# A change to a kernel

A Trainium2 kernel in Tile for eight cores. Each change is traced through the code before it is run; then its result is given, and at the end why.

## The inputs

From the reference program:

~~~python
D_MODEL = 1024
BATCH = 1
SEQ = 1024
DEPTH = 1
CHUNK = 64
A_HEADS = 8
A_KV_HEADS = 2
A_HEAD_DIM = 64
A_GROUP = A_HEADS // A_KV_HEADS
A_WINDOW = 128
A_WIN_CHUNKS = A_WINDOW // CHUNK
A_KEYS = A_WIN_CHUNKS * CHUNK
B_HEADS = 4
B_HEAD_DIM = 128
CONV_WIDTH = 4
PEER_HEADS = 8
N_KEYS = 128
N_EXPERTS = N_KEYS * N_KEYS
PEER_QUERY_DIM = 256
PEER_TOPK = 16
PEER_TOKEN_BLOCK = 128
LN_EPS = 1e-5
NORM_EPS = 1e-6
DN_ALPHA = (2 * DEPTH) ** 0.25
DN_BETA = (8 * DEPTH) ** -0.25
A_Q_W = A_HEADS * A_HEAD_DIM
A_KV_W = A_KV_HEADS * A_HEAD_DIM
B_W = B_HEADS * B_HEAD_DIM
MIX_WIDTH = A_Q_W + B_W
IN_WIDTHS = (A_Q_W, A_KV_W, A_KV_W, 3 * B_W, B_W, B_HEADS, B_HEADS)
IN_PROJ_W = sum(IN_WIDTHS)
IN_SPLITS = tuple(int(s) for s in np.cumsum(IN_WIDTHS)[:-1])
kernel_name = 'hybrid_swa_gdn_peer_deepnorm'
~~~

The reference program's inputs, by name, type and shape, before any split over the cores:

~~~text
x: bfloat16 [1, 1024, 1024]
ln_in_g: bfloat16 [1024]
ln_in_b: bfloat16 [1024]
w_in: bfloat16 [1, 1024, 2824]
conv_w: bfloat16 [1, 4, 1536]
a_sinks: bfloat16 [1, 8]
b_a_log: bfloat16 [1, 4]
b_dt_bias: bfloat16 [1, 4]
b_norm_w: bfloat16 [1, 128]
w_out: bfloat16 [1, 1024, 1024]
ln1_g: bfloat16 [1, 1024]
ln1_b: bfloat16 [1, 1024]
w_query: bfloat16 [1, 1024, 2048]
sub_keys: bfloat16 [1, 8, 2, 128, 128]
expert_u: bfloat16 [1, 16384, 1024]
expert_v: bfloat16 [1, 16384, 1024]
ln2_g: bfloat16 [1, 1024]
ln2_b: bfloat16 [1, 1024]
~~~

## The kernel

This version passes the check below. Parts that the changes do not touch are left out, as marked.

~~~python
import numpy as np
import ml_dtypes
import concourse.bass as bass
import concourse.tile as tile
from concourse import mybir
BF = mybir.dt.bfloat16
F16 = mybir.dt.float16
F32 = mybir.dt.float32
I32 = mybir.dt.int32
ACT = mybir.ActivationFunctionType
OP = mybir.AluOpType
AX = mybir.AxisListType
GROUPS = [list(range(8))]
ALPHA = 2.0 ** 0.25
LN_EPS = 1e-5
NORM_EPS = 1e-6
PAIRS = [(a, 16 // (a + 1)) for a in range(8)]
NCAND = sum(n for _, n in PAIRS) + 8
LEVELS = 6
def input_shard_spec():
    eight = ("core_a", "core_b", "hbm")
    return {"expert_u": (None, eight, None), "expert_v": (None, eight, None)}
def _tables():
# ... lines 24 to 64 left out
    mrow[0] = -30000.0
    idt = np.eye(128).astype(np.float16)
    idb = np.concatenate([np.eye(128), np.broadcast_to(np.repeat(np.arange(128), 2)[None, :], (128, 256))], axis=1).astype(ml_dtypes.bfloat16)
    return idt, idb, cb, off, cf, foff, ci, flag, mrow
def kernel(tc, ins, outs):
    nc = tc.nc
    V, S, G, T, D = nc.vector, nc.scalar, nc.gpsimd, nc.tensor, nc.sync
# ... lines 72 to 89 left out
    keep = tc.alloc_tile_pool(name="keep", bufs=1)
    ps = tc.alloc_tile_pool(name="ps", bufs=6, space=bass.MemoryType.PSUM)
    def pst(name, dt=F32, tag="p", n=512):
        return ps.tile([128, n if dt == F32 else 2 * n], dt, name=name, tag=tag, bufs={"p": 5, "q": 2, "w": 1}[tag])
    def fl(ap):
        return ap.rearrange("p a b -> p (a b)")
    uT = keep.tile([128, 16, 8, 128], BF, name="uT")
    hAll = keep.tile([128, 8, 8, 128], F16, name="hAll")
    wb = keep.tile([128, 8, 2056], BF, name="wb", tag="b1")
    wat = keep.tile([128, 8, 768], BF, name="wat", tag="b2")
    hT1 = keep.tile([128, 8, 128], F16, name="hT1")
    sel4 = keep.tile([128, 896], F16, name="sel4")
    idt = sel4[:, 384:512]
    idb = keep.tile([128, 384], BF, name="idb")
    identb = idb[:, 0:128]
    iota2 = idb[:, 128:384]
    mhalf = keep.tile([128, 16], F32, name="mhalf")
    one1 = keep.tile([128, 1], F32, name="one1")
    g2b = keep.tile([128, 2, 256], BF, name="g2b")
    epsl = keep.tile([128, 1], F32, name="epsl")
    G.memset(epsl[:], LN_EPS / ALPHA ** 2)
    skT = keep.tile([128, 16, 128], BF, name="skT")
    cf = keep.tile([128, cf_np.shape[1]], F32, name="cf")
    ci = keep.tile([128, 128], I32, name="ci")
    colv = keep.tile([128, 80], F32, name="colv")
    wt0 = keep.tile([128, 512], F16, name="wt0")
    V.memset(wt0[:], 0.5)
    G.memset(sel4[:], 0.0)
    G.memset(mhalf[:], -0.5)
    G.memset(one1[:], 1.0)
    eps6 = keep.tile([128, 1], F32, name="eps6")
    G.memset(eps6[:], NORM_EPS)
    w1 = tc.alloc_tile_pool(name="w1", bufs=1)
    wa = tc.alloc_tile_pool(name="wa", bufs=1)
    xo = wa.tile([128, 1024], BF, name="xo")
    xh = wa.tile([64, 1024], BF, name="xh")
    vecs = wa.tile([128, 128], BF, name="vecs")
# ... lines 127 to 136 left out
    flag = w1.tile([128, 1], F32, name="flag")
    mrow = w1.tile([128, 1], F32, name="mrow")
    msk = w1.tile([128, 8], F32, name="msk")
    D.dma_start(out=flag[:], in_=flag_d[bass.ds(pid, 1), :, :].rearrange("o p f -> (o p) f"))
    def wload(t, c0, c1, base):
        D.dma_start(out=t[:, :, c0 - base:c1 - base], in_=w_in[:, c0:c1].rearrange("(k p) c -> p k c", p=128))
    wload(wb, 1280, 1792, 768)
    wload(wb, 2816, 2824, 768)
    small = w1.tile([128, 16], BF, name="small")
    D.dma_start(out=small[:, 8:12], in_=ins["b_a_log"][0:1, :].to_broadcast([128, 4]))
    D.dma_start(out=small[:, 12:16], in_=ins["b_dt_bias"][0:1, :].to_broadcast([128, 4]))
    D.dma_start(out=cf[:], in_=cf_d[:, :])
    cb = w1.tile([128, cb_np.shape[1]], F16, name="cb")
# ... lines 150 to 152 left out
    wload(wat, 0, 768, 0)
    D.dma_start(out=small[:, 0:8], in_=ins["a_sinks"][0:1, :].to_broadcast([128, 8]))
    D.dma_start(out=mrow[:], in_=mrow_d[bass.ds(pid, 1), :, :].rearrange("o p f -> (o p) f"))
    wload(wb, 2304, 2816, 768)
    D.dma_start(out=cb[:, off["bias"]:], in_=cb_d[:, off["bias"]:])
    D.dma_start(out=msk[:], in_=msk_d[bass.ds(pid, 1), :, :].rearrange("o p f -> (o p) f"))
    nw = w1.tile([128, 128], BF, name="nw")
    D.dma_start(out=nw[:], in_=ins["b_norm_w"][0:1, :].to_broadcast([128, 128]))
    wo = w1.tile([128, 8, 1024], BF, name="wo")
    skn = w1.tile([128, 16, 128], BF, name="skn")
    D.dma_start(out=ci[:], in_=ci_d[:, :])
    D.dma_start(out=skn[:], in_=sk[:, :, :, :].rearrange("h p n c -> n (h p) c"))
    def uload(a, b):
        D.dma_start(out=uT[:, a:b, :, :].rearrange("p e k c -> p e (k c)"), in_=eu[128 * a:128 * b, :].rearrange("(e p) d -> p e d", p=128))
# ... lines 167 to 169 left out
    def C(k, a=0, n=128):
        return cb[:, off[k] + a:off[k] + a + n]
    def CF(k, a=0, n=128):
        return cf[:, foff[k] + a:foff[k] + a + n]
    def b4(ap, n=4):
        return ap.unsqueeze(1).to_broadcast([128, n, 128])
    def rsq(out, in_, eps, scale=1.0):
        n, m = out.shape[0], out.shape[1]
        V.tensor_scalar(out, in_, scale, eps, OP.mult, OP.add)
        V.reciprocal(out, out)
        S.activation(out, out, ACT.Sqrt)
    def stats(srcs, n, nm, pool, eps):
        st = pool.tile([n, len(srcs), 6], F32, name="st" + nm)
        mv = pool.tile([n, 2], F32, name="mv" + nm)
        rs = pool.tile([n, 1], F32, name="rs" + nm)
        nb = pool.tile([n, 1], F32, name="nb" + nm)
        for i in range(len(srcs)):
            V.bn_stats(st[:, i, :], srcs[i])
        V.bn_aggr(mv[:], fl(st[:]))
        rsq(rs[:], mv[:, 1:2], eps)
        V.scalar_tensor_tensor(nb[:], mv[:, 0:1], -1.0, rs[:], OP.mult, OP.mult)
        return mv, rs, nb
    ET = mybir.EngineType
    order = tc.manual_schedule(engines={ET.PE, ET.Activation, ET.DVE})
    order.__enter__()
    cp = (V.tensor_copy, S.copy)
    pwarm = pst("pwarm", tag="w")
    def warm(n):
        for _ in range(n):
            T.matmul(pwarm[:], wt0[:, 0:128], wt0[:], start=True, stop=True)
    def warms(n):
        for _ in range(n):
            T.matmul(pwarm[:, 0:128], wt0[:, 0:128], wt0[:, 0:128], start=True, stop=True)
    S.preload_act_table_set("sqrt_and_others")
    warm(8)
    xno = wa.tile([128, 1024], F16, name="xno")
    xnh = wa.tile([64, 1024], F16, name="xnh")
# ... lines 207 to 209 left out
    jk = wa.tile([64, 1024], BF, name="jk")
    sto = w1.tile([128, 2, 6], F32, name="sto")
    mvo = w1.tile([128, 2], F32, name="mvo")
    rso = w1.tile([128, 1], F32, name="rso")
    mvh = w1.tile([64, 4], F32, name="mvh")
# ... lines 215 to 223 left out
    dg = wa.tile([128, 12, 4, 128], BF, name="dg")
    BLK = [4, 5, 6, 7, 8, 9, 10, 11, 0, 1, 2, 3]
    def mkdg(b, eng):
        sc = colv[:, 32 + b:80:12].unsqueeze(2).to_broadcast([128, 4, 128])
        eng.tensor_tensor(dg[:, b, :, :], b4(identb), sc, OP.mult)
    S.preload_act_table_set("natural_log_exp_and_others")
    V.tensor_scalar(xno[:], xo[:], mvo[:, 0:1], rso[:], OP.subtract, OP.mult)
    V.tensor_scalar(xnh[:], xh[:], mvh[:, 1:2], mvh[:, 3:4], OP.add, OP.mult)
    hT = w1.tile([128, 8, 192], F16, name="hT")
    warm(2)
    for ks in (range(0, 5), range(5, 8)):
        ph = pst("ph", F16)
        b0_ = ks[0]
        for k in ks:
            T.transpose(ph[:, 192 * (k - b0_) + 64:192 * (k - b0_) + 192], xno[:, 128 * k:128 * (k + 1)], idt)
        for k in ks:
            T.transpose(ph[:, 192 * (k - b0_):192 * (k - b0_) + 64], xnh[:, 128 * k:128 * (k + 1)], sel4[0:64, 384:448])
        for k in ks:
            src = ph[:, 192 * (k - b0_):192 * (k - b0_) + 192]
            if k < 5:
                V.tensor_scalar(hT[:, k, :], src, colv[:, k:k + 1], colv[:, 8 + k:9 + k], OP.mult, OP.add)
            else:
                S.activation(hT[:, k, :], src, ACT.Identity, bias=colv[:, 8 + k:9 + k], scale=colv[:, k:k + 1])
# ... lines 247 to 250 left out
    xc = wa.tile([128, 12, 131], F16, name="xc")
    pcs = {}
    def chan(n, eng=None):
        if n % 2 == 0:
            pcs[n // 2] = pst("pc")
        pc = pcs[n // 2]
        b = n % 2
        c0 = 128 * BLK[n]
        for k in range(8):
            T.matmul(pc[:, 131 * b:131 * (b + 1)], wb[:, k, c0:c0 + 128], hT[:, k, 61:192], start=k == 0, stop=k == 7)
        if eng:
            eng(fl(xc[:, n - 1:n + 1, :]), pc[:, 0:262])
    qkv = w1.tile([128, 12, 128], F16, name="qkv")
    zs = w1.tile([128, 512], F16, name="zs")
    def conv(g, half=None):
        if half != 1:
            pcs["cv"] = pst("pcv")
        pcv = pcs["cv"]
        for b in range(4):
            if half is not None and b // 2 != half:
                continue
            s = 4 * g + b
            for tp in range(4):
                T.matmul(pcv[:, 128 * b:128 * (b + 1)], xc[:, s, tp:tp + 128], dg[:, BLK[s], tp, :], start=tp == 0, stop=tp == 3)
        if half != 0:
            S.activation(fl(qkv[:, BLK[4 * g]:BLK[4 * g] + 4, :]), pcv[:], ACT.Silu)
    eg = w1.tile([128, 16], F32, name="eg")
    decT = w1.tile([128, 4, 128], F16, name="decT")
    ab = w1.tile([128, 8], F32, name="ab")
    gt = w1.tile([128, 8, 4], F32, name="gt")
    eal = w1.tile([128, 4], F32, name="eal")
    beta = w1.tile([128, 4], F32, name="beta")
    nbeta = w1.tile([128, 4], F32, name="nbeta")
    gu = wa.tile([128, 4, 128], F32, name="gu")
    gg = gt[:, 4, :]
    sq = wa.tile([128, 8, 128], F16, name="sq")
    ssq = w1.tile([128, 8], F32, name="ssq")
    rq = w1.tile([128, 8], F32, name="rq")
    fac = w1.tile([128, 24], F32, name="fac")
    qk = w1.tile([128, 4, 4, 128], F16, name="qk", tag="t4")
    wk = w1.tile([128, 4, 2, 128], F16, name="wk")
    kd = w1.tile([128, 4, 128], F16, name="kd")
    qkT = w1.tile([128, 4, 4, 128], F16, name="qkT")
    dgl = w1.tile([128, 2, 4, 128], F16, name="dgl")
    qa = w1.tile([128, 8, 128], F16, name="qa")
    G.memset(qa[:], 0.0)
    mT = w1.tile([128, 4, 128], F16, name="mT")
    inT = w1.tile([128, 4, 128], F16, name="inT")
    cnT = w1.tile([128, LEVELS, 4, 128], F16, name="cnT", tag="t8")
    dT = w1.tile([128, 4, 128], F16, name="dTl")
    dn = w1.tile([128, 4, 128], F16, name="dnl")
    ka = w1.tile([128, 192], F16, name="ka")
    va0 = w1.tile([128, 128], F16, name="va0")
    kk = w1.tile([128, 2, 192], F16, name="kk")
    va1 = w1.tile([64, 128], F16, name="va1")
    def l2s(o):
        V.tensor_tensor(sq[:, o:o + 4, :], qkv[:, o:o + 4, :], qkv[:, o:o + 4, :], OP.mult)
    def l2(o):
        V.tensor_reduce(ssq[:, o:o + 4], sq[:, o:o + 4, :], AX.X, OP.add)
        if o:
            S.activation(rq[:, o:o + 4], ssq[:, o:o + 4], ACT.Ln, bias=eps6[:])
            S.activation(rq[:, o:o + 4], rq[:, o:o + 4], ACT.Exp, scale=-0.5)
        else:
            V.tensor_scalar(rq[:, o:o + 4], ssq[:, o:o + 4], NORM_EPS, None, OP.add)
            G.tensor_tensor(rq[:, o:o + 4], rq[:, o:o + 4], mhalf[:, 0:4], OP.pow)
    def scl(dst, o, f):
        V.tensor_tensor(dst, qkv[:, o:o + 4, :], f.unsqueeze(2).to_broadcast([128, 4, 128]), OP.mult)
    def tr4(n, eng):
        pt = pst("pt", F16)
        for h in range(4):
            T.transpose(pt[:, 128 * h:128 * (h + 1)], qk[:, n, h, :], idt)
        eng(fl(qkT[:, n, :, :]), pt[:, 0:512])
    S.activation(eal[:], small[:, 8:12], ACT.Exp)
    pab = pst("pab")
    for k in range(8):
        T.matmul(pab[:, 0:8], hT[:, k, 64:192], wb[:, k, 2048:2056], start=k == 0, stop=k == 7)
    chan(0)
    V.tensor_copy(ab[:], pab[:, 0:8])
    V.tensor_tensor(gt[:, 0, :], ab[:, 0:4], small[:, 12:16], OP.add)
    V.tensor_scalar(gt[:, 1, :], gt[:, 0, :], -1.0, None, OP.mult)
    V.tensor_tensor(gt[:, 1, :], gt[:, 1, :], gt[:, 0, :], OP.max)
    S.activation(gt[:, 5, :], ab[:, 4:8], ACT.Exp, scale=-1.0)
    S.activation(gt[:, 2, :], gt[:, 1, :], ACT.Exp, scale=-1.0)
    S.activation(gt[:, 2, :], gt[:, 2, :], ACT.Ln, bias=one1[:])
    S.preload_act_table_set("silu_and_others")
    chan(1, V.tensor_copy)
    chan(2)
    chan(3, V.tensor_copy)
    V.scalar_tensor_tensor(gt[:, 3, :], gt[:, 0, :], 0.0, gt[:, 2, :], OP.max, OP.add)
    V.scalar_tensor_tensor(gt[:, 4, :], gt[:, 3, :], -1.0, eal[:], OP.mult, OP.mult)
    for h in range(4):
        V.tensor_scalar(gu[:, h, :], CF("up"), gg[:, h:h + 1], None, OP.mult)
    conv(0)
    pg = pst("pg")
    T.matmul(pg[:, 0:4], CF("tri"), gg, start=True, stop=True)
    T.matmul(pg[:, 4:8], CF("up"), gg, start=True, stop=True)
    T.matmul(pg[:, 8:12], CF("cm", 0), gg, start=True, stop=True)
    T.matmul(pg[:, 12:16], CF("cm", 128), gg, start=True, stop=True)
    pd = pst("pd")
    for h in range(4):
        T.matmul(pd[:, 128 * h:128 * (h + 1)], gu[:, h, :], CF("tri"), start=True, stop=True)
    S.preload_act_table_set("natural_log_exp_and_others")
    l2s(4)
    l2(4)
    V.tensor_scalar(gt[:, 5, :], gt[:, 5, :], 1.0, None, OP.add)
    V.reciprocal(beta[:], gt[:, 5, :])
    V.tensor_scalar(nbeta[:], beta[:], -1.0, None, OP.mult)
    V.tensor_scalar(gt[:, 6, :], beta[:], 2.0, None, OP.mult)
    scl(qk[:, 2, :, :], 4, rq[:, 4:8])
    V.tensor_tensor(mT[:], b4(idt), gt[:, 6, :].unsqueeze(2).to_broadcast([128, 4, 128]), OP.mult)
    S.activation(eg[:], pg[:, 0:16], ACT.Exp)
    S.activation(fl(decT[:]), pd[:], ACT.Exp)
    chan(4)
    tr4(2, S.copy)
    pbb = pst("pbb")
    T.matmul(pbb[:], wt0[:, 0:128], fl(mT[:]), start=True, stop=True)
    chan(5, S.copy)
    V.tensor_tensor(qk[:, 3, :, :], pbb[:].rearrange("p (a b) -> p a b", a=4), decT[:], OP.mult)
    V.tensor_tensor(cnT[:, 0, :, :], qk[:, 3, :, :], b4(C("lv", 0)), OP.mult)
    pkk = pst("pkk")
    for h in range(4):
        T.matmul(pkk[:, 128 * h:128 * (h + 1)], qkT[:, 2, h, :], qkT[:, 2, h, :], start=True, stop=True)
    pk4 = pkk[:].rearrange("p (a b) -> p a b", a=4)
    V.tensor_tensor(dT[:], pk4, cnT[:, 0, :, :], OP.mult)
    V.tensor_tensor(dT[:], dT[:], b4(idt), OP.add)
    V.tensor_tensor(mT[:], pk4, qk[:, 3, :, :], OP.mult)
    chan(6)
    chan(7, S.copy)
    pt = pst("ptd", F16)
    for h in range(4):
        T.transpose(pt[:, 128 * h:128 * (h + 1)], dT[:, h, :], idt)
    V.tensor_copy(fl(dn[:]), pt[:, 0:512])
    V.tensor_tensor(cnT[:, 1, :, :], mT[:], b4(C("lv", 128)), OP.mult)
    V.tensor_tensor(fac[:, 12:16], rq[:, 4:8], beta[:], OP.mult)
    V.tensor_tensor(fac[:, 16:20], fac[:, 12:16], eg[:, 0:4], OP.mult)
    V.scalar_tensor_tensor(fac[:, 20:24], rq[:, 4:8], -1.0, eg[:, 4:8], OP.mult, OP.mult)
    S.preload_act_table_set("silu_and_others")
    chan(8)
    conv(1)
    G.tensor_tensor(kd[:], qkv[:, 4:8, :], fac[:, 20:24].unsqueeze(2).to_broadcast([128, 4, 128]), OP.mult)
    for c in range(2):
        G.tensor_tensor(dgl[:, c, :, :], b4(idt), eg[:, 8 + 4 * c:12 + 4 * c].unsqueeze(2).to_broadcast([128, 4, 128]), OP.mult)
    bia = C("bias", 0, 1536).rearrange("p (h e) -> p h e", h=8)
    G.tensor_scalar(bia[:, :, 0:64], bia[:, :, 0:64], mrow[:], None, OP.add)
    def f_qa(js):
        def f():
            if js[0] == 0:
                pcs["qa"] = pst("pq", tag="q")
            pq = pcs["qa"]
            for j in js:
                for k in range(8):
                    T.matmul(pq[:, 128 * j:128 * (j + 1)], wat[:, k, 128 * j:128 * (j + 1)], hT[:, k, 64:192], start=k == 0, stop=k == 7)
            if js[-1] == 3:
                S.activation(qa[0:64, 0:8:2, :], pq[0:64, :].rearrange("p (a b) -> p a b", a=4), ACT.Copy, scale=0.125)
                S.activation(qa[64:128, 1:8:2, :], pq[64:128, :].rearrange("p (a b) -> p a b", a=4), ACT.Copy, scale=0.125)
        return f
    def f_ka():
        pk = pst("pk", tag="q")
        for k in range(8):
            T.matmul(pk[:, 0:192], wat[:, k, 512:640], hT[:, k, :], start=k == 0, stop=k == 7)
        V.tensor_copy(ka[:], pk[:, 0:192])
    def f_va():
        pcs["va"] = pst("pva", tag="q")
        for k in range(8):
            T.matmul(pcs["va"][:, 0:128], hT[:, k, 0:128], wat[:, k, 640:768], start=k == 0, stop=k == 7)
        V.tensor_copy(va0[:], pcs["va"][:, 0:128])
    def f_vb():
        pvb = pst("pvb", tag="q")
        for k in range(8):
            T.matmul(pvb[0:64, 0:128], hT[:, k, 128:192], wat[:, k, 640:768], start=k == 0, stop=k == 7)
        V.tensor_copy(va1[:], pvb[0:64, 0:128])
    def f_z(n):
        if n == 0:
            pcs["z"] = pst("pz", tag="q")
        for k in range(4 * n, 4 * n + 4):
            T.matmul(pcs["z"][:], hT[:, k, 64:192], wb[:, k, 1536:2048], start=k == 0, stop=k == 7)
        if n:
            pass
    def f_wv(h0):
        for h in (h0, h0 + 1):
            S.activation(wk[:, h, 0, :], qkv[:, 8 + h, :], ACT.Copy, scale=nbeta[:, h:h + 1])
    def f_kbe():
        scl(wk[:, :, 1, :], 4, fac[:, 16:20])
    def f_q0():
        G.tensor_scalar(fac[:, 0:4], rq[:, 0:4], 128.0 ** -0.5, None, OP.mult)
        G.tensor_tensor(fac[:, 4:8], fac[:, 0:4], eg[:, 0:4], OP.mult)
        for n in range(2):
            G.tensor_tensor(qk[:, n, :, :], qkv[:, 0:4, :], fac[:, 4 * n:4 * n + 4].unsqueeze(2).to_broadcast([128, 4, 128]), OP.mult)
        G.tensor_tensor(inT[:], decT[:], b4(C("triT")), OP.mult)
    def f_cn(l):
        return lambda: V.tensor_tensor(cnT[:, l, :, :], mT[:], b4(C("lv", 128 * l)), OP.mult)
    fills = [[f_cn(2), lambda: chan(9, V.tensor_copy)], [f_cn(3), lambda: chan(10), lambda: chan(11, S.copy)],
             [lambda: conv(2, 0), f_cn(4)], [lambda: conv(2, 1), f_kbe],
             [f_qa((0,)), lambda: l2s(0), lambda: f_wv(0)], [f_qa((1,)), lambda: l2(0), lambda: f_wv(2)],
             [f_qa((2,)), f_cn(5), f_q0], [f_qa((3,))],
             [f_ka], [f_va]]
    cur = [(dT[:, 2 * g:2 * g + 2, :], dn[:, 2 * g:2 * g + 2, :]) for g in range(2)]
    for l in range(1, LEVELS):
        ys = []
        for g in range(2):
            py = pst("py")
            for h in range(2):
                T.matmul(py[:, 128 * h:128 * (h + 1)], cnT[:, l, 2 * g + h, :], cur[g][1][:, h, :], start=True, stop=g == 0)
                if g:
                    T.matmul(py[:, 128 * h:128 * (h + 1)], idt, idt, start=False, stop=True)
            y = w1.tile([128, 2, 128], F16, name="y%d%d" % (g, l % 2))
            if g:
                S.copy(fl(y[:]), py[:, 0:256])
            else:
                V.tensor_tensor(y[:], py[:, 0:256].rearrange("p (a b) -> p a b", a=2), b4(idt, 2), OP.add)
            ys.append(y)
        for f in fills[2 * l - 2]:
            f()
        new = []
        for g in range(2):
            last = l == LEVELS - 1
            pn = pst("pn")
            for h in range(2):
                T.matmul(pn[:, 128 * h:128 * (h + 1)], ys[g][:, h, :], cur[g][0][:, h, :], start=True, stop=True)
                if not last:
                    T.matmul(pn[:, 256 + 128 * h:256 + 128 * (h + 1)], cur[g][0][:, h, :], ys[g][:, h, :], start=True, stop=True)
            nx = w1.tile([128, 2, 2, 128], F16, name="nx%d%d" % (g, l % 2))
            w = 256 if last else 512
            cp[g](nx[:].rearrange("p a b c -> p (a b c)")[:, 0:w], pn[:, 0:w])
            new.append((nx[:, 0, :, :], nx[:, 1, :, :]))
        cur = new
        for f in fills[2 * l - 1]:
            f()
    def f_kk():
        pk2 = pst("pk2", tag="q")
        for n in range(2):
            T.matmul(pk2[:, 192 * n:192 * (n + 1)], C("dup", 128 * n), ka[:], start=True, stop=True)
        S.copy(fl(kk[:]), pk2[:, 0:384])
    def DT(h):
        return cur[h // 2][0][:, h % 2, :]
    wa.release()
    wm = tc.alloc_tile_pool(name="wm", bufs=1, reuse_waits="tile")
    wkc = wm.tile([128, 4, 2, 128], F16, name="wkc")
    for hh in range(2):
        pw = pst("pw")
        for h in range(2):
            T.matmul(pw[:, 256 * h:256 * (h + 1)], DT(2 * hh + h), fl(wk[:, 2 * hh + h, :, :]), start=True, stop=True)
        cp[hh](wkc[:, 2 * hh:2 * hh + 2, :, :].rearrange("p a b c -> p (a b c)"), pw[:])
    aT = wm.tile([128, 2, 4, 128], F16, name="aT")
    a0 = wm.tile([128, 4, 128], F16, name="a0")
    b0 = wm.tile([128, 4, 128], F16, name="b0")
    def op_d(c):
        pa = pst("pa")
        T.matmul(pa[:], idt, fl(dgl[:, c, :, :]), start=True, stop=False, skip_group_check=True)
        return pa
    def op_a(c, l_, r_, dst, eng, pa=None):
        pa = pa or op_d(c)
        for h in range(4):
            T.matmul(pa[:, 128 * h:128 * (h + 1)], l_(h), r_(h), start=False, stop=True, skip_group_check=True)
        eng(dst, pa[:])
    r0, r1 = slice(0, 64), slice(64, 128)
    pa1 = op_d(1)
    f_vb()
    op_a(1, lambda h: wkc[r1, h, 1, :], lambda h: kd[r1, h, :], fl(aT[:, 1, :, :]), V.tensor_copy, pa1)
    pb = pst("pb")
    for h in range(4):
        T.matmul(pb[:, 128 * h:128 * (h + 1)], kd[r0, h, :], wkc[r0, h, 0, :], start=True, stop=True)
    S.copy(fl(b0[:]), pb[:])
    op_a(0, lambda h: kd[r0, h, :], lambda h: wkc[r0, h, 1, :], fl(a0[:]), V.tensor_copy)
    pbt = pst("pbt", tag="q")
    for h in range(4):
        T.matmul(pbt[:, 128 * h:128 * (h + 1)], kd[r1, h, :], wkc[r1, h, 0, :], start=h == 0, stop=False, skip_group_check=True)
    f_kk()
    atb = wm.tile([128, 1024], F16, name="atb", tag="ab2")
    for h in range(4):
        T.matmul(pbt[:, 128 * h:128 * (h + 1)], aT[:, 1, h, :], b0[:, h, :], start=False, stop=True, skip_group_check=True)
    S.copy(atb[:, 512:1024], pbt[:])
    for g in range(2):
        pat = pst("pat")
        for h in (2 * g, 2 * g + 1):
            T.matmul(pat[:, 128 * (h % 2):128 * (h % 2) + 128], a0[:, h, :], aT[:, 1, h, :], start=True, stop=True)
        cp[g](atb[:, 256 * g:256 * (g + 1)], pat[:, 0:256])
    S.preload_act_table_set("exp_and_others")
    sAll = hAll[:].rearrange("p r k t -> p r (k t)")
    with tc.collective(replica_groups=GROUPS, shared_outs=[sAll], sems=1) as cc:
        inc = cc.remote_dma_broadcast_einops(sAll, atb[:], remote_sem=cc.sems[0], repeat="R p f -> S p R f")
        cc.wait_inc(cc.sems[0], inc, acquire=[sAll])
    wqs = keep.tile([128, 8, 2048], BF, name="wqs", tag="b1")
    G.tensor_copy(wqs[:, :, 0:1], sAll[:, :, 0:1])
    for k in range(8):
        D.dma_start(out=wqs[:, k, :], in_=wq[128 * k:128 * (k + 1), :])
    nws = wm.tile([128, 128], F16, name="nws")
    zw = wm.tile([128, 4, 128], F16, name="zw")
    mx = wm.tile([128, 8], F32, name="mx")
    nmx = wm.tile([128, 8], F32, name="nmx")
    esk = wm.tile([128, 8], F32, name="esk")
    den = wm.tile([128, 8], F32, name="den")
    prT = wm.tile([128, 8, 128], F16, name="prT", tag="a2")
    prT2 = wm.tile([64, 8, 128], F16, name="prT2")
    yt = wm.tile([128, 1024], F16, name="yt")
    yT = wm.tile([128, 8, 128], F16, name="yT")
    mid = wm.tile([128, 8, 128], F16, name="mid")
    G.tensor_tensor(mid[:, 4:8, :], b4(idt), msk[:, 4:8].unsqueeze(2).to_broadcast([128, 4, 128]), OP.mult)
    G.tensor_tensor(mid[:, 1:4, :], b4(idt, 3), msk[:, 1:4].unsqueeze(2).to_broadcast([128, 3, 128]), OP.mult)
    zc = wm.tile([128, 512], F16, name="zc")
    def f_u(e, eng=None):
        for m in range(2):
            pt = pst("pu", BF)
            for k in range(4):
                T.transpose(pt[:, 128 * k:128 * (k + 1)], uT[:, e, 4 * m + k, :], identb)
            (eng or cp[m])(fl(uT[:, e, 4 * m:4 * m + 4, :]), pt[:, 0:512])
    def f_ue(e, m, eng):
        pt = pst("pu", BF)
        for k in range(4):
            T.transpose(pt[:, 128 * k:128 * (k + 1)], uT[:, e, 4 * m + k, :], identb)
        return lambda: eng(fl(uT[:, e, 4 * m:4 * m + 4, :]), pt[:, 0:512])
    def f_uh(e, m, eng):
        f_ue(e, m, eng)()
    tr4(1, S.copy)
    for g2 in range(4):
        p_ = pst("psc")
        h0 = 4 * (g2 // 2) + g2 % 2
        T.matmul(p_[:, 0:384], idt, bia[:, h0:h0 + 3:2, :], start=True, stop=False, skip_group_check=True)
        for u in range(2):
            h = h0 + 2 * u
            T.matmul(p_[:, 192 * u:192 * (u + 1)], qa[:, h, :], kk[:, h // 4, :], start=False, stop=True, skip_group_check=True)
        hs = slice(h0, h0 + 3, 2)
        V.tensor_reduce(mx[:, hs], p_[:, 0:384].rearrange("p (u e) -> p u e", u=2), AX.X, OP.max)
        V.tensor_tensor(mx[:, hs], mx[:, hs], small[:, hs], OP.max)
        V.tensor_scalar(nmx[:, hs], mx[:, hs], -1.0, None, OP.mult)
        if g2 == 0:
            pr = w1.tile([128, 8, 192], F16, name="pr", tag="t8")
        for u in range(2):
            h = h0 + 2 * u
            S.activation(pr[:, h, :], p_[:, 192 * u:192 * u + 192], ACT.Exp, bias=nmx[:, h:h + 1], accum_out=den[:, h:h + 1])
    V.tensor_tensor(esk[:], small[:, 0:8], nmx[:], OP.add)
    S.activation(esk[:], esk[:], ACT.Exp)
    f_z(0)
    f_z(1)
    kcT = wm.tile([128, 4, 128], F16, name="kcT")
    pkc = pst("pkc", tag="q")
    for h in range(4):
        T.matmul(pkc[:, 128 * h:128 * (h + 1)], wk[:, h, 1, :], DT(h), start=True, stop=True)
    V.tensor_copy(fl(kcT[:]), pkc[:])
    tr4(0, V.tensor_copy)
    pa0 = op_d(0)
    S.activation(zs[:], pcs["z"][:], ACT.Tanh, scale=0.5)
    op_a(0, lambda h: wkc[r0, h, 1, :], lambda h: kd[r0, h, :], fl(aT[:, 0, :, :]), S.copy, pa0)
    V.tensor_tensor(den[:], den[:], esk[:], OP.add)
    V.tensor_scalar(den[:], den[:], ALPHA, None, OP.mult)
    S.preload_act_table_set("sqrt_and_others")
    pm = []
    def pm_gen():
        for n in range(2):
            p_ = pst("pm", tag="q")
            pm.append(p_)
            T.matmul(p_[:], idt, hres[:, 512 * n:512 * (n + 1)], start=True, stop=False)
            yield
        for n in range(2):
            for k in range(4):
                T.matmul(pm[n][:], yT[:, k, :], wo[:, k, 512 * n:512 * (n + 1)], start=False, stop=False)
                yield
    pmg = pm_gen()
    def pmf(n):
        for _ in range(n):
            next(pmg, None)
    pt = pst("ptp", F16)
    for h in (0, 2, 1, 3, 4, 6, 5, 7):
        T.transpose(pt[:, 128 * h:128 * (h + 1)], pr[:, h, 0:128], idt)
    V.tensor_copy(fl(prT[:]), pt[:])
    V.scalar_tensor_tensor(zs[:], zs[:], 1.0, pcs["z"][:], OP.add, OP.mult)
    pt = pst("ptp2", F16)
    for h in range(8):
        T.transpose(pt[0:64, 128 * h:128 * (h + 1)], pr[:, h, 128:192], idt)
    V.tensor_copy(fl(prT2[:]), pt[0:64, :])
    pqk = pst("pqk")
    for h in range(4):
        T.matmul(pqk[:, 128 * h:128 * (h + 1)], qkT[:, 2, h, :], qkT[:, 0, h, :], start=True, stop=True)
    hres = wm.tile([128, 1024], F16, name="hres", tag="a2")
    def f_res():
        pt = pst("pres", F16)
        for k in range(8):
            T.transpose(pt[:, 128 * k:128 * (k + 1)], hT[:, k, 64:192], idt)
        return lambda: V.tensor_copy(hres[:], pt[:])
    def f_pya():
        pya = pst("pya")
        for h in range(8):
            kv = h // 4
            T.matmul(pya[:, 64 * h:64 * h + 64], prT[:, h, :], va0[:, 64 * kv:64 * kv + 64], start=h == 0, stop=False, skip_group_check=True)
        for h in range(8):
            kv = h // 4
            T.matmul(pya[:, 64 * h:64 * h + 64], prT2[:, h, :], va1[:, 64 * kv:64 * kv + 64], start=False, stop=True, skip_group_check=True)
        return lambda: V.tensor_tensor(yt[:, 0:512].rearrange("p (h d) -> p h d", h=8), pya[:].rearrange("p (h d) -> p h d", h=8),
                                       den[:].unsqueeze(2).to_broadcast([128, 8, 64]), OP.mult)
    st = wm.tile([128, 3, 512], F16, name="sstate")
    a5 = wm.tile([128, 4, 128], F16, name="a5n")
    a4 = wm.tile([128, 4, 128], F16, name="a4n")
    yc = wm.tile([128, 512], F16, name="yc")
    cc_ = wm.tile([128, 512], F16, name="ccomp")
    def X(r, a=0, n=512):
        return sAll[:, r, a:a + n]
    def B(r, a=0, n=512):
        return sAll[:, r, 512 + a:512 + a + n]
    def stR(r):
        return B(0) if r == 1 else st[:, r - 2, :]
    pY, pC = pst("pY", tag="q"), pst("pC", tag="q")
    pS = {}
    def mm(out, l_, r_, start=False, stop=False):
        T.matmul(out, l_, r_, start=start, stop=stop, skip_group_check=True)
    def heads(out, l_, r_, hs=range(4), stop=True, o=0, start=False):
        for h in hs:
            c = slice(128 * h, 128 * (h + 1))
            mm(out[:, 128 * h - o:128 * (h + 1) - o], l_[:, c], r_[:, c], stop=stop, start=start and h == hs[0])
    def pair(nm, add):
        p_ = [pst(nm), pst(nm)]
        mm(p_[1][:, 0:256], idt, add(1), start=True)
        return p_
    def evict(dst, p_, add):
        V.tensor_tensor(dst[:, 0:256], p_[0][:, 0:256], add(0), OP.add)
        S.copy(dst[:, 256:512], p_[1][:, 0:256])
    def addB(r):
        return lambda g: B(r, 256 * g, 256)
    def scanB(r):
        pS[r] = pair("pS", addB(r))
    def scan(r):
        for g in range(2):
            heads(pS[r][g], X(r), stR(r), (2 * g, 2 * g + 1), o=256 * g, start=g == 0)
        evict(stR(r + 1), pS[r], addB(r))
    def toSel(f):
        for g in range(2):
            f(g, psel[g])
    def pick(r, src, start=False):
        toSel(lambda g, p_: mm(p_[:, 0:256], mid[:, r, :], src[:, 256 * g:256 * (g + 1)], start=start))
    def apply(l_, r_):
        toSel(lambda g, p_: heads(p_, l_, r_, (2 * g, 2 * g + 1), o=256 * g))
    mm(pY[:], mid[:, 5, :], b4(idt), start=True)
    mm(pC[:], mid[:, 4, :], b4(idt), start=True)
    scanB(1)
    scan(1)
    V.scalar_tensor_tensor(zc[:].rearrange("p (a b) -> p a b", a=4), X(6).rearrange("p (a b) -> p a b", a=4), msk[:, 7:8], b4(mid[:, 6, :]), OP.mult, OP.add)
    pA5, pA4 = pst("pA5", F16), pst("pA4", F16)
    for h in range(4):
        T.transpose(pA5[:, 128 * h:128 * (h + 1)], X(5, 128 * h, 128), idt)
    S.copy(fl(a5[:]), pA5[:, 0:512])
    for h in range(4):
        T.transpose(pA4[:, 128 * h:128 * (h + 1)], X(4, 128 * h, 128), idt)
    scanB(2)
    scan(2)
    V.tensor_copy(fl(a4[:]), pA4[:, 0:512])
    heads(pY, fl(a5[:]), zc)
    S.copy(yc[:], pY[:])
    psel = [pst("psel", tag="w"), pst("psel")]
    pick(1, B(0), start=True)
# ... lines 699 to 701 left out
    heads(pC, fl(a4[:]), yc)
    S.copy(cc_[:], pC[:])
    V.reciprocal(den[:], den[:])
    V.tensor_tensor(inT[:], pqk[:].rearrange("p (a b) -> p a b", a=4), inT[:], OP.mult)
    apply(yc, B(4))
# ... lines 707 to 709 left out
    G.tensor_scalar(nws[:], nw[:], 0.5 / ALPHA, None, OP.mult)
    G.tensor_tensor(zw[:], zs[:].rearrange("p (h d) -> p h d", h=4), b4(nws[:]), OP.mult)
    so = wm.tile([128, 2, 512], F16, name="so")
    vn = wm.tile([128, 512], F16, name="vn")
    apply(cc_, stR(4))
    def addV(g):
        return wkc[:, 2 * g:2 * g + 2, 0, :]
    b0f = fl(b0[:])
    pS1 = pair("pS1", lambda g: b0f[:, 256 * g:256 * (g + 1)])
    def f_psk(m, eng):
        pt = pst("psk", BF)
        for n in range(8):
            T.transpose(pt[:, 128 * n:128 * (n + 1)], skn[:, 8 * m + n, :], identb)
        return lambda: eng(fl(skT[:, 8 * m:8 * m + 8, :]), pt[:])
    f_yt = f_pya()
    for g in range(2):
        cp[g](so[:, 0, 256 * g:256 * (g + 1)], psel[g][:, 0:256])
    f_yt()
    for g in range(2):
        for h in range(2):
            hh = 2 * g + h
            mm(pS1[g][:, 128 * h:128 * (h + 1)], aT[:, 0, hh, :], so[:, 0, 128 * hh:128 * (hh + 1)], start=hh == 0, stop=True)
    evict(so[:, 1, :], pS1, lambda g: b0f[:, 256 * g:256 * (g + 1)])
    f_ev = f_res()
    pvn = pair("pvn", addV)
    for c in range(2):
        r = slice(64 * c, 64 * c + 64)
        for hh in range(4):
            hs = slice(128 * hh, 128 * (hh + 1))
            o_ = slice(128 * (hh % 2), 128 * (hh % 2) + 128)
            T.matmul(pvn[hh // 2][r, o_], kcT[:, hh, r], so[:, c, hs], start=hh == 0, stop=True, skip_group_check=True)
    evict3 = lambda a: a.rearrange("p (a b) -> p a b", a=2)
    V.tensor_tensor(evict3(vn[:, 0:256]), evict3(pvn[0][:, 0:256]), addV(0), OP.add)
    S.copy(vn[:, 256:512], pvn[1][:, 0:256])
    f_ev()
    pwarm = pst("pwarm", tag="w")
# ... lines 746 to 751 left out
    for k in range(4):
        T.transpose(pt[:, 128 * k:128 * (k + 1)], yt[:, 128 * k:128 * (k + 1)], idt)
    S.copy(fl(yT[:, 0:4, :]), pt[:, 0:512])
    for hh in range(4):
        T.matmul(pot[hh // 2][:, 128 * (hh % 2):128 * (hh % 2) + 128], inT[:, hh, :], vn[:, 128 * hh:128 * hh + 128], start=False, stop=True, skip_group_check=True)
    osq = wm.tile([128, 128], F32, name="osq")
    oss = wm.tile([128, 4], F32, name="oss")
    oz = wm.tile([128, 512], F32, name="oz", tag="ab2")
# ... lines 760 to 764 left out
    pmf(10)
    V.tensor_scalar(oss[:], oss[:], 1.0 / 128, NORM_EPS, OP.mult, OP.add)
    V.reciprocal(oss[:], oss[:])
    S.activation(oss[:], oss[:], ACT.Sqrt)
    for h in range(2):
# ... lines 770 to 772 left out
    for k in range(4):
        T.transpose(pts[k // 2][:, 128 * (k % 2):128 * (k % 2) + 128], yt[:, 512 + 128 * k:640 + 128 * k], idt)
    for g in range(2):
        cp[g](fl(yT[:, 4 + 2 * g:6 + 2 * g, :]), pts[g][:, 0:256])
    f_uh(0, 0, V.tensor_copy)
    f_uh(0, 1, V.tensor_copy)
    for c0, w in ((0, 512), (512, 512)):
        for k in range(4, 8):
            T.matmul(pm[c0 // 512][:, c0 % 512:c0 % 512 + w], yT[:, k, :], wo[:, k, c0:c0 + w], start=False, stop=k == 7)
    e0, e1 = f_psk(0, V.tensor_copy), f_psk(1, S.copy)
    mv1, rs1, nb1 = stats([pm[0][:], pm[1][:]], 128, "1", wm, LN_EPS / ALPHA ** 2)
    hn1 = wm.tile([128, 1024], F16, name="hn1", tag="a2")
# ... lines 785 to 788 left out
    for k in range(8):
        T.transpose(pts[k // 5][:, 128 * (k % 5):128 * (k % 5) + 128], hn1[:, 128 * k:128 * (k + 1)], idt)
    for k in range(8):
        src = pts[k // 5][:, 128 * (k % 5):128 * (k % 5) + 128]
        if k < 5:
            V.tensor_scalar(hT1[:, k, :], src, colv[:, 16 + k:17 + k], colv[:, 24 + k:25 + k], OP.mult, OP.add)
        else:
            S.activation(hT1[:, k, :], src, ACT.Identity, bias=colv[:, 24 + k:25 + k], scale=colv[:, 16 + k:17 + k])
# ... lines 797 to 808 left out
    w2 = tc.alloc_tile_pool(name="w2", bufs=1, reuse_waits="tile")
    vs = w2.tile([128, 16, 1024], BF, name="vs", tag="vs")
    gs = w2.tile([128, 8, 16, 128], BF, name="gs", tag="gs")
    tk = w2.tile([128, 8192], F32, name="tk", tag="gr")
    pos = [0]
    def carve(words, dt, pat=None, **kw):
        a = tk[:, pos[0]:pos[0] + words]
        pos[0] += words
        if dt != F32:
            a = a.bitcast(dt)
        return a.rearrange(pat, **kw) if pat else a
    qT = carve(1024, F16, "p (a b) -> p a b", a=16)
    sp = carve(2048, F32, "p (a b) -> p a b", a=16)
    def scores(m):
        pq = pst("pss", tag="q")
        for n in range(4):
            T.matmul(pq[:, 128 * n:128 * (n + 1)], qT[:, 4 * m + n, :], skT[:, 4 * m + n, :], start=True, stop=True)
        V.scalar_tensor_tensor(sp[:, 4 * m:4 * m + 4, :].bitcast(I32), pq[:].bitcast(I32).rearrange("p (a b) -> p a b", a=4), -128, b4(ci[:]), OP.bitwise_and, OP.bitwise_or)
    order = tc.manual_schedule(engines={ET.PE, ET.Activation, ET.DVE})
    order.__enter__()
    v16 = carve(256, F32, "p (a b) -> p a b", a=16)
    sp2 = carve(512, F32, "p (a b) -> p a b", a=4)
    def top16(m):
        for n in range(4 * m, 4 * m + 4):
            V.max(v16[:, n, 0:8], sp[:, n, :])
            V.match_replace(sp2[:, n % 4, :], v16[:, n, 0:8], sp[:, n, :], -3.0e38)
            V.max(v16[:, n, 8:16], sp2[:, n % 4, :])
    for m in range(4):
        pq = pst("pqq") if m else pq0
        for n in range(4 if m else 0):
            c0 = 128 * (4 * m + n)
            for k in range(8):
                T.matmul(pq[:, 128 * n:128 * (n + 1)], wqs[:, k, c0:c0 + 128], hT1[:, k, :], start=k == 0, stop=k == 7)
        S.copy(fl(qT[:, 4 * m:4 * m + 4, :]), pq[:])
        if m:
            scores(m - 1)
            top16(m - 1)
    act = keep.tile([128, 16, 1024], BF, name="act", tag="b1")
    ohb = keep.tile([128, 6, 1024], BF, name="ohb", tag="b2")
    G.tensor_copy(uT[:, 1:16, 0, 0:1], hAll[:, 0, 0, 0:15].unsqueeze(2))
    for a in range(1, 16):
        D.dma_start_transpose(out=uT[:, a, :, :], in_=eu[128 * a:128 * a + 128, :])
    G.tensor_copy(vs[:, :, 0:1], hAll[:, 0, 0, 0:16].unsqueeze(2))
    for e in range(4):
        D.dma_start(out=vs[:, 4 * e:4 * e + 4, :], in_=ev[512 * e:512 * (e + 1), :].rearrange("(i p) d -> p i d", p=128))
    G.tensor_copy(g2b[:, :, 0:1], hAll[:, 0, 0, 0:2].unsqueeze(2))
    for n, k in enumerate(("ln2_g", "ln2_b")):
        D.dma_start(out=g2b[:, n, :], in_=ins[k][0:1, :].rearrange("o (q c) -> o q c", q=4).to_broadcast([32, 4, 256]))
    groups = [(i, hf) for i in range(16) for hf in range(2)]
    gd = [0]
    def sgroup(n):
        for i, hf in groups[gd[0]:gd[0] + n]:
            pu = pst("pSu")
            for k in range(8):
                T.matmul(pu[:], uT[:, i, k, :], hAll[:, 4 * hf:4 * hf + 4, k, :], start=k == 0, stop=k == 7)
            S.activation(act[:, i, 512 * hf:512 * (hf + 1)], pu[:], ACT.Gelu)
        gd[0] += n
# ... lines 866 to 880 left out
    for eng, dst, A, B in ((G, cid, i1m, xx[:, :, 1, :]), (V, cand, vv[:, :, 0, :], vv[:, :, 1, :])):
        o = 0
        for a, n in PAIRS:
            eng.tensor_tensor(dst[:, :, o:o + n], A[:, :, a:a + 1].to_broadcast([128, 8, n]), B[:, :, 0:n], OP.add)
            o += n
        eng.tensor_tensor(dst[:, :, o:o + 8], A[:, :, 8:16], B[:, :, 0:1].to_broadcast([128, 8, 8]), OP.add)
    G.tensor_copy(cidi, cid)
    cm = carve(8, F32)
    V.tensor_scalar(cm, cand[:, :, 0], 0.25, None, OP.add)
    V.tensor_tensor(cand, cand, cm.unsqueeze(2).to_broadcast([128, 8, NCAND]), OP.subtract)
    V.scalar_tensor_tensor(cand.bitcast(I32), cand.bitcast(I32), -16384, cidi, OP.bitwise_and, OP.bitwise_or)
    c16 = carve(128, F32, "p (a b) -> p a b", a=8)
# ... lines 893 to 906 left out
    S.activation(ge, c16, ACT.Exp)
    V.tensor_reduce(gz, ge, AX.X, OP.add)
    V.reciprocal(gz, gz)
    V.tensor_tensor(sel[:, 2, :].rearrange("p (a b) -> p a b", a=8), ge, gz.unsqueeze(2).to_broadcast([128, 8, 16]), OP.mult)
    sgroup(1)
    pt = pst("psel", tag="q")
    for n in range(3):
        T.transpose(pt[:, 128 * n:128 * (n + 1)], sel[:, n, :], CF("ident"))
    selT = keep.tile([128, 3, 128], BF, name="selT")
    V.tensor_copy(fl(selT[:]), pt[:, 0:384])
    sgroup(1)
    NB = 8
    for b in range(128 // NB):
        t0 = b * NB
        o2 = ohb[:, 2 * (b % 3), :].rearrange("p (a i t) -> p a i t", a=NB // 2, t=2)
        o1 = ohb[:, 2 * (b % 3) + 1, :].rearrange("p (a i t) -> p a i t", a=NB // 2, t=2)
        io = iota2.rearrange("p (i t) -> p i t", t=2).unsqueeze(1).to_broadcast([128, NB // 2, 128, 2])
        def sl(n):
            return selT[:, n, t0:t0 + NB].rearrange("p (a t) -> p a t", t=2).unsqueeze(2).to_broadcast([128, NB // 2, 128, 2])
        V.tensor_tensor(o2, io, sl(1), OP.is_equal)
        V.tensor_tensor(o1, io, sl(0), OP.is_equal)
        V.tensor_tensor(o1, o1, sl(2), OP.mult)
        for q4 in range(NB // 4):
# ... lines 930 to 933 left out
            tt = t0 + 4 * q4
            S.copy(gs[:, :, :, tt:tt + 4].rearrange("p c i t -> p (c i) t"), pG[:].rearrange("p (t i) -> p i t", t=4))
        if b % 3:
            sgroup(1)
    gr = w2.tile([128, 8, 16, 128], BF, name="gr", tag="gr")
# ... lines 939 to 942 left out
    TPS = [32, 32, 24, 24, 16]
    NP = len(TPS)
    T0 = [sum(TPS[:n]) for n in range(NP)]
    psob = w2.tile([128, 8192], BF, name="pso", tag="gs")
# ... lines 947 to 958 left out
    def gmul(n, i0, i1):
        t = slice(T0[n], T0[n] + TPS[n])
        for r in range(0, 8, 4):
            a_ = act4[:, i0:i1, r:r + 4, t].rearrange("p i r t -> p r i t")
            V.tensor_tensor(a_, a_, gr[:, r:r + 4, i0:i1, t], OP.mult)
    def fsum(n):
# ... lines 965 to 968 left out
        if n < NP - 2:
            acc = sb[n][:, 256:256 + 16 * tp].bitcast(F32)
            V.tensor_reduce(acc, psr[n].rearrange("p r f -> p f r"), AX.X, OP.add)
            V.tensor_tensor(y.rearrange("p (j t q) -> p j q t", j=2, q=4), acc.rearrange("p (j q t) -> p j q t", j=2, q=4), hr, OP.add)
        else:
            T.matmul(pf[:, 0:8 * tp], idt, hr, start=True, stop=False)
            for r in range(8):
                T.matmul(pf[:, 0:8 * tp], identb, psr[n][:, r, :], start=False, stop=r == 7)
            V.tensor_copy(y.rearrange("p (j t q) -> p j q t", j=2, q=4), pf[:, 0:8 * tp].rearrange("p (j q t) -> p j q t", j=2, q=4))
        fst["pf"], fst["y"] = pf, y
    def ftr(n):
        m = 4 * TPS[n]
        py = pst("pfy", tag="q")
        for j in range(2):
            T.matmul(py[0:m, 128 * j:128 * (j + 1)], fst["y"][:, m * j:m * (j + 1)], idt, start=True, stop=True)
        st = w2.tile([128, 6], F32, name="stf%d" % n)
        mv = w2.tile([128, 2], F32, name="mvf%d" % n)
        V.bn_stats(st[0:m, :], py[0:m, 0:256])
        V.bn_aggr(mv[0:m, :], st[0:m, :])
        V.scalar_tensor_tensor(mv[0:m, 1:2], mv[0:m, 0:1], mv[0:m, 0:1], mv[0:m, 1:2], OP.mult, OP.add)
        fst["mv"], fst["py"] = mv, py
    def fout(n):
        D.dma_start(out=od[4 * T0[n]:4 * (T0[n] + TPS[n])], in_=fin[n])
    def fln(n):
        tp = TPS[n]
        m = 4 * tp
        pf, py, mv = fst["pf"], fst["py"], fst["mv"]
        T.matmul(pf[0:m, 256:258], CF("comb")[0:m, 0:m], mv[0:m, :], start=True, stop=True)
        ms = w2.tile([128, 4], F32, name="msf%d" % n)
# ... lines 998 to 1002 left out
        V.scalar_tensor_tensor(tmp, py[0:m, 0:256], mean, g2b[0:m, 0, :], OP.subtract, OP.mult)
        V.reciprocal(ms[0:m, 3:4], ms[0:m, 3:4])
        V.scalar_tensor_tensor(ob, tmp, ms[0:m, 3:4], g2b[0:m, 1, :], OP.mult, OP.add)
        with tc.collective(replica_groups=GROUPS, shared_outs=[fin[n]], sems=1) as cc:
            inc = cc.remote_dma_broadcast_einops(fin[n], ob, remote_sem=cc.sems[0], repeat="R p f -> S p R f")
# ... lines 1008 to 1042 left out
~~~

## The check

Each version is built for the chip and then run in the instruction-level simulator with its race detector on. The run must end, and the outputs must be finite and agree with the reference within bounds. A version can fail by a data race, a semaphore race, a deadlock, NaN or inf, wrong values, a read of memory that it has not written, or a refusal by the build. The simulator fills memory that was never written with NaN and refuses most reads of bytes that still belong to an earlier tile. Tile gives a tile its slot at its first write; tiles of one tag take their slots in the order in which the code first writes them, while other ready work may be reordered; a deadlock over slots is found when the kernel is built.

## Change 1, to the kernel above

~~~diff
--- before.py
+++ after.py
@@ -331,9 +331,14 @@
     V.tensor_tensor(gt[:, 1, :], gt[:, 1, :], gt[:, 0, :], OP.max)
     S.activation(gt[:, 5, :], ab[:, 4:8], ACT.Exp, scale=-1.0)
     S.activation(gt[:, 2, :], gt[:, 1, :], ACT.Exp, scale=-1.0)
+    V.tensor_scalar(gt[:, 5, :], gt[:, 5, :], 1.0, None, OP.add)
+    V.reciprocal(beta[:], gt[:, 5, :])
+    V.tensor_scalar(nbeta[:], beta[:], -1.0, None, OP.mult)
+    V.tensor_scalar(gt[:, 6, :], beta[:], 2.0, None, OP.mult)
     S.activation(gt[:, 2, :], gt[:, 2, :], ACT.Ln, bias=one1[:])
     S.preload_act_table_set("silu_and_others")
     chan(1, V.tensor_copy)
+    V.tensor_tensor(mT[:], b4(idt), gt[:, 6, :].unsqueeze(2).to_broadcast([128, 4, 128]), OP.mult)
     chan(2)
     chan(3, V.tensor_copy)
     V.scalar_tensor_tensor(gt[:, 3, :], gt[:, 0, :], 0.0, gt[:, 2, :], OP.max, OP.add)
@@ -352,18 +357,13 @@
     S.preload_act_table_set("natural_log_exp_and_others")
     l2s(4)
     l2(4)
-    V.tensor_scalar(gt[:, 5, :], gt[:, 5, :], 1.0, None, OP.add)
-    V.reciprocal(beta[:], gt[:, 5, :])
-    V.tensor_scalar(nbeta[:], beta[:], -1.0, None, OP.mult)
-    V.tensor_scalar(gt[:, 6, :], beta[:], 2.0, None, OP.mult)
     scl(qk[:, 2, :, :], 4, rq[:, 4:8])
-    V.tensor_tensor(mT[:], b4(idt), gt[:, 6, :].unsqueeze(2).to_broadcast([128, 4, 128]), OP.mult)
     S.activation(eg[:], pg[:, 0:16], ACT.Exp)
     S.activation(fl(decT[:]), pd[:], ACT.Exp)
+    pbb = pst("pbb")
+    T.matmul(pbb[:], wt0[:, 0:128], fl(mT[:]), start=True, stop=True)
     chan(4)
     tr4(2, S.copy)
-    pbb = pst("pbb")
-    T.matmul(pbb[:], wt0[:, 0:128], fl(mT[:]), start=True, stop=True)
     chan(5, S.copy)
     V.tensor_tensor(qk[:, 3, :, :], pbb[:].rearrange("p (a b) -> p a b", a=4), decT[:], OP.mult)
     V.tensor_tensor(cnT[:, 0, :, :], qk[:, 3, :, :], b4(C("lv", 0)), OP.mult)
@@ -386,7 +386,6 @@
     V.scalar_tensor_tensor(fac[:, 20:24], rq[:, 4:8], -1.0, eg[:, 4:8], OP.mult, OP.mult)
     S.preload_act_table_set("silu_and_others")
     chan(8)
-    conv(1)
     G.tensor_tensor(kd[:], qkv[:, 4:8, :], fac[:, 20:24].unsqueeze(2).to_broadcast([128, 4, 128]), OP.mult)
     for c in range(2):
         G.tensor_tensor(dgl[:, c, :, :], b4(idt), eg[:, 8 + 4 * c:12 + 4 * c].unsqueeze(2).to_broadcast([128, 4, 128]), OP.mult)
@@ -439,11 +438,11 @@
         G.tensor_tensor(inT[:], decT[:], b4(C("triT")), OP.mult)
     def f_cn(l):
         return lambda: V.tensor_tensor(cnT[:, l, :, :], mT[:], b4(C("lv", 128 * l)), OP.mult)
-    fills = [[f_cn(2), lambda: chan(9, V.tensor_copy)], [f_cn(3), lambda: chan(10), lambda: chan(11, S.copy)],
-             [lambda: conv(2, 0), f_cn(4)], [lambda: conv(2, 1), f_kbe],
-             [f_qa((0,)), lambda: l2s(0), lambda: f_wv(0)], [f_qa((1,)), lambda: l2(0), lambda: f_wv(2)],
-             [f_qa((2,)), f_cn(5), f_q0], [f_qa((3,))],
-             [f_ka], [f_va]]
+    fills = [[f_cn(2), lambda: conv(1, 0)], [f_cn(3), lambda: conv(1, 1), lambda: chan(9, V.tensor_copy)],
+             [lambda: chan(10), f_cn(4)], [lambda: chan(11, S.copy)],
+             [lambda: conv(2, 0), lambda: f_wv(0)], [lambda: conv(2, 1), f_kbe, lambda: f_wv(2)],
+             [f_qa((0,)), lambda: l2s(0), f_cn(5)], [f_qa((1,)), lambda: l2(0), f_q0],
+             [f_qa((2,)), f_ka], [f_qa((3,)), f_va]]
     cur = [(dT[:, 2 * g:2 * g + 2, :], dn[:, 2 * g:2 * g + 2, :]) for g in range(2)]
     for l in range(1, LEVELS):
         ys = []
@@ -561,7 +560,7 @@
         return lambda: eng(fl(uT[:, e, 4 * m:4 * m + 4, :]), pt[:, 0:512])
     def f_uh(e, m, eng):
         f_ue(e, m, eng)()
-    tr4(1, S.copy)
+    tr4(1, V.tensor_copy)
     for g2 in range(4):
         p_ = pst("psc")
         h0 = 4 * (g2 // 2) + g2 % 2
~~~

### Trace

1. The diff, in order.
 - Hunk 1: four V operations (`gt[:, 5, :]` add, `beta`, `nbeta`, `gt[:, 6, :]`) move up to just before the Ln. The V write of `mT` moves up to after `chan(1, ...)`.
 - Hunk 2: these five lines leave their old place. `pbb` (tag "p") and its matmul move ahead of `chan(4)` and `tr4(2, ...)`.
 - Hunk 3: `conv(1)` leaves its place after `chan(8)`.
 - Hunk 4: `fills` is redealt. `conv(1)` is split into halves; `chan(9..11)`, `conv(2)`, `l2s(0)`, `l2(0)`, `f_q0`, `f_qa`, `f_kbe` and `f_wv` move later; `f_ka` and `f_va` now run beside `f_qa`.
 - Hunk 5: `tr4(1, ...)` evicts with V in place of S.

2. Hunk 1 operands. `V.tensor_scalar(gt[:, 5, :], ...)` reads what `S.activation(gt[:, 5, :], ab[:, 4:8], ACT.Exp, scale=-1.0)` wrote two lines above. `beta` reads slot 5, and `nbeta` and slot 6 read `beta`, all after their writers. Could the pinned orders cross? S runs the slot 5 Exp (needs `ab`), the slot 2 Exp (needs V's max into slot 1), then Ln. V runs the max first, then waits for the slot 5 Exp. Neither waits on a later operation of the other, so no cycle arises. The Ln on slot 2 shares no bytes with slots 5 and 6.

3. Early `mT`. `mT` is its own `w1` tile, and its operands are `idt`, already used by the transposes of `hT`, and `gt[:, 6, :]`. Is it overwritten before its reader? The next writer is `V.tensor_tensor(mT[:], pk4, qk[:, 3, :, :], OP.mult)`, after the `pbb` matmul in the code. That V line also needs `qk[:, 3]`, which is computed from `pbb`, so the data itself orders it.

4. Moved `pbb`: tag "p" has five slots. By then `pab`, `pc` 0 and `pc` 1 have V evictions ahead, and `pcv` of `conv(0)` has its Silu. Live are `pg`, `pd` and `pbb` (3), then `pc` 2 from `chan(4)` (4), then `pt` of `tr4` (5). `pg` and `pd` drain through S's `eg` and `decT`, which precede S's `tr4` copy. `pcv` drains through the Silu, earlier still on S. Next comes `pkk`: `pc` 2 leaves with `chan(5, S.copy)`, and `pbb` with V's `qk[:, 3]` product. That product needs only `pbb` and `decT`, so the five slots suffice.

5. `conv(1)` removed before the `kd` line. With g=1, `BLK[4]` is 8, so it writes `qkv[:, 8:12, :]`. `kd` reads `qkv[:, 4:8, :]`, written by `conv(0)` since `BLK[0]` is 4. The `dgl` and `bia` lines read no `qkv`. The only printed readers of blocks 8 to 11 are `f_wv` lines, now in fills[4] and fills[5]; the Silu is in fills[1].

6. The halves. `conv(1, 0)` takes a new `pcv` and does b=0,1 (s=4,5). `conv(1, 1)` reuses it for s=6,7 and runs the Silu. No other `conv` falls between, so `pcs["cv"]` is still that tile. `xc[4:8]` was evicted by `chan(5, ...)` and `chan(7, ...)`. Each column block finishes its four taps before another `start` in that bank, so clearing the written-bits, which on trn2 covers the whole bank as the Trainium skill's PSUM page states, costs no partial sum.

7. Tag "p" at l=1, now with two long holders. `pc` 4 from `chan(8)` is held until `chan(9, V.tensor_copy)` in fills[1]. Tiles: `pc` 4, `py` 0, `py` 1, `pcv`, `pn` 0 makes five; `pn` 1 is the sixth. Does it find a slot? `py` 0 is released by V's `y` add, `py` 1 by S's copy; both `y` operations precede these needs on their engines, and PE needs `y` for `pn` anyway. A strict rotation would instead give `pn` 1 the slot of `pc` 4, whose release lies later on PE: a cycle.

8. Is the allocation a rotation? The unchanged code decides. `pqk` is allocated before `scanB(1)` and read only by the `inT` product after `scan(2)`. In between come first `pS` twice, `pA5`, `pA4`, `pS` twice. The fifth after `pqk` would rotate onto it, and V would reach `inT` only after `evict` of `scan(2)`. That kernel passes, so a freed slot is taken, and step 7 closes on `py` 0.

9. Other trips. l=2: `py` ×2, `pc` 5 from `chan(10)`, `pn` ×2: five at most; `chan(11, S.copy)` evicts `pc` 5 in fills[3]. l=3: `py` ×2, `pcv` from `conv(2, 0)`, `pn` ×2; `conv(2, 1)` ends it in fills[5], reading `xc[10:12]` complete since fills[3]. l=4 and l=5 hold no extra "p" tile.

10. Level factors: level l reads `cnT[:, l]`. `f_cn(2)` is in fills[0], `f_cn(3)` in fills[1], `f_cn(4)` in fills[2], and `f_cn(5)` in fills[6] (l=4), before level 5's first matmul. `mT` keeps its contents throughout. `fills` still has ten lists for indices 0 to 9.

11. Tag "q", two slots. `pq` opens in fills[6] with `f_qa((0,))` and drains on S in fills[9]. `f_ka` in fills[8] takes the second, drained by V's copy to `ka`. `f_va` in fills[9] takes a third tile after either drain. Neither drain waits on `f_va`. Each `f_qa` column group is whole within one call.

12. The q path: `conv(2, 1)` Silu (fills[5]), `l2s(0)` (fills[6]), `l2(0)`, then `f_q0` (fills[7]). `rq[:, 0:4]` comes through G's pow before `f_q0` on G, and the two share `rq` as a tracked tile. `qk[:, 0:2]` and `inT` are read only after the loop. `f_kbe` and `f_wv` finish `wk` by fills[5], and `wkc` reads it after. `sq`, `xc` and `dg` from `wa` have their last code uses before `wa.release()`.

13. Activation tables. After the second `silu_and_others` preload, S runs copies, ACT.Copy with scale, and the two Silus until `exp_and_others`. `l2(0)` takes the pow branch, so no Exp or Ln slips in; a wrong set is excluded.

14. Hunk 5: V reads a float16 PSUM tile and writes SBUF `qkT[:, 1]`; the skill's PSUM page allows V to read any dtype there, and `tr4(0, V.tensor_copy)` has the same form. V waits for PE's transposes, which wait for G's `f_q0`. `f_q0` needs V only for `l2(0)` and earlier, so no loop closes. `qkT[:, 1]`'s reader falls in left-out lines; it would be a tracked tile under the same name.

15. Forecast. The riskiest new access is `pn` 1 at l=1 beside the held `pc` 4 and `pcv`; the `y` add that frees `py` 0 closes it. Every moved read still follows its writer, and no slot cycle or table mismatch was found. The version is expected to pass.

Verdict before the run: it passes the check (chance of passing: 89 in 100).

### Result

The version passed the check.

## Why change 1 passed

A near version read memory that it had not written, or went out of bounds:

~~~text
concourse.bass_interp.WorkerFailure: Worker process crashed during simulation: 1 (exit code 1), 2 (exit code 1), 3 (exit code 1), 4 (exit code 1), 5 (exit code 1), 6 (exit code 1), 7 (exit code 1), 8 (exit code 1)
Worker 1 raised RuntimeError: Attempt to read data for sbuf tensor qkv_267 (id: 44) accessed memory that's uninitialized
(The other workers' errors are in this exception's `raised`, and on stderr.)
~~~

From that version to this one:

~~~diff
--- before.py
+++ after.py
@@ -441,6 +441,6 @@
     fills = [[f_cn(2), lambda: conv(1, 0)], [f_cn(3), lambda: conv(1, 1), lambda: chan(9, V.tensor_copy)],
              [lambda: chan(10), f_cn(4)], [lambda: chan(11, S.copy)],
-             [lambda: conv(2, 0), lambda: l2s(0)], [lambda: conv(2, 1), f_kbe],
-             [f_qa((0,)), f_cn(5), lambda: f_wv(0), lambda: l2(0)], [f_qa((1,)), lambda: f_wv(2), f_q0],
+             [lambda: conv(2, 0), lambda: f_wv(0)], [lambda: conv(2, 1), f_kbe, lambda: f_wv(2)],
+             [f_qa((0,)), lambda: l2s(0), f_cn(5)], [f_qa((1,)), lambda: l2(0), f_q0],
              [f_qa((2,)), f_ka], [f_qa((3,)), f_va]]
     cur = [(dT[:, 2 * g:2 * g + 2, :], dn[:, 2 * g:2 * g + 2, :]) for g in range(2)]
~~~

The easiest place to break was the redealt q path. `conv(2, ...)` has g=2 and `BLK[8]` is 0, so it writes `qkv[:, 0:4, :]`. That write is the Silu under `if half != 0`, so only the call `conv(2, 1)` makes it. `l2s(0)` reads the same four blocks.

In this version `lambda: conv(2, 1)` is in fills[5] (l=3) and `lambda: l2s(0)` in fills[6] (l=4). `l2(0)` and `f_q0` follow in fills[7]. The list order puts the writer first in the code, and Tile then makes the reader wait for it.

The near version had `[lambda: conv(2, 0), lambda: l2s(0)]` in fills[4] and the Silu one list later. V's multiply into `sq` therefore came in the code before any write of `qkv[:, 0:4, :]`, and no dependency on a later write could hold it. The message names `qkv_267` as uninitialized. It does not name the reading instruction; by the printed code it is that multiply, since the other readers of `qkv` in the lists, `f_wv`, `f_kbe` and `f_q0`, come after their writers in both versions, and `l2(0)` reads `sq`, not `qkv`. The rule that a read of unwritten memory fails comes from the message and the check, the order from the code.

On a chip. No chip run of this version is shown, and a pass in the simulator leaves that open.

The trace in hindsight. Step 12 decided it: "`conv(2, 1)` Silu (fills[5]), `l2s(0)` (fills[6])" is the order that the near version lacked. One detail of step 1 is false: `f_wv` does not move later, since `f_wv(0)` stays in fills[4] and `f_wv(2)` in fills[5], as before the change. The verdict does not rest on it.

Step 15 ranked the `pn` 1 slot as riskiest; the near run shows the `qkv` order to be the place that broke. The recount of step 7 holds: `pc` 4, `py` twice, `pcv`, `pn` 0 make five, and `pn` 1 is the sixth. Steps 7 and 8 rested on an inference about slot reuse, drawn from `pqk`; the pass agrees with it, and strict rotation was not run. Step 14 left the reader of `qkT[:, 1]` in left-out lines; the pass settles that doubt for the simulator only.

To carry over. When deferred closures such as `fills` are redealt and a producer is split into halves, find which half makes the write and check that each reader of those blocks comes in a later place in the list order.
